# A change to a kernel

A Trainium2 kernel in raw Bass. Each change is traced through the code before it is run; then its result is given, and at the end why.

## The inputs

From the reference program:

~~~python
D_MODEL = 1024
BATCH = 1
SEQ = 512
DEPTH = 1
DEC_BATCH = 8
DEC_SEQ = 8
PAST_LEN = 1024
PAGE_SIZE = 128
H_NSA = 8
DK = 64
G_KV = 2
HPG = H_NSA // G_KV
KV_SLOTS = 4
CMP_STRIDE = 16
CMP_BLOCK = 2 * CMP_STRIDE
SLC_BLOCK = 64
N_SELECT = 16
WINDOW = 512
Q_BLOCK = 128
H_GLA = 4
DK_GLA = 64
DV_GLA = 128
GATE_RANK = 16
GATE_TAU = 16.0
GLA_CHUNK = 64
N_BUCKETS = 32
MAX_DISTANCE = 128
PEER_HEADS = 8
N_KEYS = 128
N_EXPERTS = N_KEYS * N_KEYS
PEER_QDIM = 256
PEER_TOPK = 16
PEER_BLOCK = 128
EPS = 1e-6
NEG = -1e30
FORCE = 1e4
IN_SIZES = (H_NSA * DK,) + (G_KV * DK,) * 6 + (3 * H_NSA, H_GLA * DK_GLA, H_GLA * DK_GLA, H_GLA * DV_GLA, GATE_RANK, H_GLA * DV_GLA)
D_IN = sum(IN_SIZES)
D_MIX = H_NSA * DK + H_GLA * DV_GLA
kernel_name = 'hybrid_nsa_gla_peer_step'
~~~

The reference program's inputs, by name, type and shape:

~~~text
x_prompt: float32 [1, 512, 1024]
x_sample: float32 [8, 8, 1024]
cache_kv: float32 [80, 128, 4, 2, 64]
cache_win: float32 [8, 512, 2, 2, 64]
state_gla: float32 [8, 4, 64, 128]
page_table: int32 [8, 8]
norm1_g: float32 [1024]
w_in: float32 [1024, 2856]
qn_g: float32 [64]
kn_cmp_g: float32 [64]
kn_slc_g: float32 [64]
kn_win_g: float32 [64]
cmp_w_pos: float32 [2, 2, 32]
cmp_proj: float32 [2, 2, 64, 64]
rel_bias: float32 [32, 8]
nsa_gate_b: float32 [24]
nsa_out_g: float32 [512]
gla_a_up: float32 [16, 256]
gla_a_b: float32 [256]
gla_out_g: float32 [128]
w_out: float32 [1024, 1024]
norm2_g: float32 [1024]
peer_wq: float32 [1024, 2048]
peer_qn_g: float32 [256]
peer_k1: float32 [8, 128, 128]
peer_k2: float32 [8, 128, 128]
peer_u: float32 [16384, 1024]
peer_v: float32 [16384, 1024]
~~~

## The kernel

This version passes the check below. Parts that the changes do not touch are left out, as marked.

~~~python
from contextlib import ExitStack
import numpy as np
import concourse.bass as bass
from concourse import mybir
ALU = mybir.AluOpType
ACT = mybir.ActivationFunctionType
F32 = mybir.dt.float32
F32R = mybir.dt.float32r
BF16 = mybir.dt.bfloat16
I32 = mybir.dt.int32
U32 = mybir.dt.uint32
X = mybir.AxisListType.X
P = 128
D = 1024
KD = D // P
SEQ = 512
DEC_B, DEC_T = 8, 8
NT = SEQ // P + 1
TOK = NT * P
NTOK = SEQ + DEC_B * DEC_T
PAST, PAGE = 1024, 128
NPAGE = PAST // PAGE
H, DK, G, HPG = 8, 64, 2, 4
STRIDE = 16
NSUB = PAGE // STRIDE
WIN = 512
HG, DKG, DVG, RANK = 4, 64, 128, 16
TAU = 16.0
NB, MAXD = 32, 128
PH, NKEY, PQ, TOPK = 8, 128, 256, 16
# ... lines 31 to 33 left out
SIZES = dict(q=H * DK, kc=G * DK, vc=G * DK, ks=G * DK, vs=G * DK, kw=G * DK, vw=G * DK, gate=3 * H,
             qg=HG * DKG, kg=HG * DKG, vg=HG * DVG, al=RANK, rg=HG * DVG)
# ... lines 36 to 41 left out
DMAX = PAST + DEC_T - 1
LVEC = DMAX + P + 1
class Shared:
    pass
def part(S, name, lo=0, hi=NT):
# ... lines 47 to 49 left out
def sb(nc, ctx, name, shape, dt=F32):
    return ctx.enter_context(nc.sbuf_tensor(name, shape, dt))
def load_start(nc, S):
# ... lines 53 to 55 left out
    with nc.Block() as block:
        @block.sync
        def _(sp):
# ... lines 59 to 61 left out
            sp.dma_start(S.ident[:], S.c_ident[:, :]).then_inc(s_in, 16)
# ... lines 63 to 71 left out
def norm_transposed(nc, S, tag, x, xn, gain, out_T):
    with ExitStack() as ctx:
        stat = sb(nc, ctx, f"{tag}_stat", [P, 2, NT])
        gcol = sb(nc, ctx, f"{tag}_gcol", [P, KD])
        s_g = nc.alloc_semaphore(f"{tag}_gain_loaded")
# ... lines 77 to 81 left out
        s_ev = nc.alloc_semaphore(f"{tag}_chunk_moved")
        with nc.Block() as block:
            @block.sync
            def _(sp):
                with nc.allow_non_contiguous_dma(reason="1024 gains, one per partition and chunk"):
                    sp.dma_start(gcol[:], gain.rearrange("(k p) -> p k", p=P)).then_inc(s_g, 16)
            @block.scalar
            def _(act):
# ... lines 90 to 95 left out
                act.wait_ge(s_g, 16)
                for k in range(KD):
                    act.wait_ge(s_tr, k + 1)
                    act.activation(out_T[:, k, :], S.ps2[:, k % 4, 0:TOK], ACT.Copy,
                                   scale=gcol[:, k:k + 1]).then_inc(s_ev, 1)
# ... lines 101 to 110 left out
            def _(pe):
                pe.wait_ge(s_xn, NT)
                for k in range(KD):
                    if k >= 4:
                        pe.wait_ge(s_ev, k - 3)
                    for t in range(NT):
                        last = pe.transpose(S.ps2[:, k % 4, t * P:(t + 1) * P], xn[:, t, k * P:(k + 1) * P], S.ident[:])
                    last.then_inc(s_tr, 1)
def project_in(nc, S):
    with ExitStack() as ctx:
# ... lines 121 to 131 left out
        with nc.Block() as block:
            @block.tensor
            def _(pe):
                pe.wait_ge(s_w, 16 * KD)
                with pe.Fori(0, PCH) as c:
                    for t in range(NT):
                        pe.wait_ge(s_free, c * NT + t + 1)
                        for k in range(KD):
                            mm = pe.matmul(S.ps[:, t, 0:PCW], hT[:, k, t * P:(t + 1) * P],
                                           w[:, k, bass.ds(c * PCW, PCW)], start=(k == 0), stop=(k == KD - 1))
                        mm.then_inc(s_mm, 1)
            @block.vector
            def _(dve):
                dve.sem_inc(s_free, NT)
                with dve.Fori(0, PCH) as c:
                    for t in range(NT):
                        dve.wait_ge(s_mm, c * NT + t + 1)
                        dve.tensor_copy(S.pj[:, t, bass.ds(c * PCW, PCW)], S.ps[:, t, 0:PCW]).then_inc(s_free, 1)
def head_norms(nc, S):
    with ExitStack() as ctx:
        sq = sb(nc, ctx, "qk_sq", [P, NT, 12, DK])
        ms = sb(nc, ctx, "qk_ms", [P, NT, 12])
        rs = sb(nc, ctx, "qk_rs", [P, NT, 12])
        gb = sb(nc, ctx, "gate_b", [P, 3 * H])
        s_gb = nc.alloc_semaphore("gate_bias_loaded")
# ... lines 157 to 169 stand in the diff
                sp.dma_start(S.kv_prompt[0].rearrange("(t p) a g d -> p t (a g d)", p=P), kv(0, 4)).then_inc(s_out, 16)
                sp.dma_start(S.kv_sample.rearrange("b t a g d -> (b t) (a g d)"), kv(4, 5)[0:64, 0, :]).then_inc(s_out, 16)
                sp.dma_start(S.win_prompt[0].rearrange("(t p) a g d -> p t (a g d)", p=P), wv(0, 4)).then_inc(s_out, 16)
                sp.dma_start(S.win_sample[:, 0:WIN - DEC_T].rearrange("b t a g d -> b (t a g d)"),
                             S.cache_win[:, DEC_T:WIN].rearrange("b t a g d -> b (t a g d)")).then_inc(s_out, 16)
# ... lines 175 to 181 stand in the diff
                    v = src.rearrange("p t (h d) -> p t h d", d=DK)
                    dve.tensor_tensor(sq[:, :, lo:hi, :], v, v, ALU.mult)
                dve.drain()
                dve.tensor_reduce(ms[:], sq[:], X, ALU.add)
                dve.drain()
# ... lines 187 to 190 left out
                dve.tensor_tensor(S.gates[:], part(S, "gate"),
                                  gb[:].unsqueeze(1).to_broadcast([P, NT, 3 * H]), ALU.add).then_inc(s_zg, 1)
                dve.wait_ge(s_rs, 1)
                for lo, hi, src in ((0, 8, q), (8, 10, ks), (10, 12, kw)):
                    v = src.rearrange("p t (h d) -> p t h d", d=DK)
                    dve.tensor_tensor(sq[:, :, lo:hi, :], v,
                                      rs[:, :, lo:hi].unsqueeze(3).to_broadcast([P, NT, hi - lo, DK]), ALU.mult)
# ... lines 198 to 202 left out
                for i, lo, dst in ((1, 8, ks), (2, 10, kw)):
                    dve.tensor_tensor(dst.rearrange("p t (h d) -> p t h d", d=DK), sq[:, :, lo:lo + 2, :],
                                      S.gains[:, i:i + 1, :].unsqueeze(1).to_broadcast([P, NT, 2, DK]), ALU.mult)
                dve.drain().then_inc(s_fin, 1)
            @block.scalar
            def _(act):
# ... lines 209 to 226 stand in the diff
        s_rv = nc.alloc_semaphore("bias_vec_stored")
        s_t = nc.alloc_semaphore("bias_tiles_loaded")
        s_tr = nc.alloc_semaphore("qk_block_transposed")
        s_ea = nc.alloc_semaphore("qk_even_block_moved")
        s_ed = nc.alloc_semaphore("qk_odd_block_moved")
        s_gl = nc.alloc_semaphore("sample_gates_loaded")
        s_gs = nc.alloc_semaphore("sample_gates_stored")
        s_fl = nc.alloc_semaphore("bias_rows_flipped")
        s_fe = nc.alloc_semaphore("bias_rows_moved")
        scuts = [(a, min(a + 512, PAST + DEC_T)) for a in range(0, PAST + DEC_T, 512)]
        NFLIP = H + len(scuts)
        cuts = [(a, min(a + 512, LVEC)) for a in range(0, LVEC, 512)]
        sources = [S.qp[:, :, j * P:(j + 1) * P] for j in range(4)] + [part(S, "ks"), part(S, "kw")]
        targets = [S.qT[:, j, :] for j in range(4)] + [S.ksT[:], S.kwT[:]]
# ... lines 241 to 258 stand in the diff
                sp.dma_start(flipped[:], bass.AP(S.rv_t, DMAX - 384 - (P - 1), [[1, P], [LVEC, H], [1, 512]])).then_inc(s_t, 16)
                for bb in range(2):
                    for h in range(H):
                        lo = bb * 64 + h * DEC_T
                        sp.dma_start(sflip[lo:lo + DEC_T, :],
                                     bass.AP(S.rv_t, h * LVEC + DMAX - PAST - (DEC_T - 1),
# ... lines 265 to 277 stand in the diff
                dve.wait_ge(s_mm, 1)
                for i, (a, b) in enumerate(cuts):
                    dve.tensor_copy(vec[:, a:b], S.ps[0:H, 5 + i, 0:b - a])
                dve.drain().then_inc(s_vec, 1)
                dve.tensor_tensor(S.w16[:].rearrange("p a b n -> p (a b) n"),
                                  wpos[:].rearrange("p a b -> p (a b)").unsqueeze(2).to_broadcast([P, 8, NSUB]),
                                  msub[:].unsqueeze(1).to_broadcast([P, 8, NSUB]), ALU.mult)
                for i in (1, 3, 5):
                    dve.wait_ge(s_tr, i + 1)
                    dve.tensor_copy(targets[i], S.ps2[:, i % 2, 0:TOK]).then_inc(s_ed, 1)
                for i in range(NFLIP):
                    dve.wait_ge(s_fl, i + 1)
                    dst = S.toep[:, i, :] if i < H else S.sbias[:, scuts[i - H][0]:scuts[i - H][1]]
                    dve.tensor_copy(dst, S.ps[:, i % 2, 0:dst.shape[-1]]).then_inc(s_fe, 1)
            @block.scalar
            def _(act):
                for i in (0, 2, 4):
                    act.wait_ge(s_tr, i + 1)
                    act.activation(targets[i], S.ps2[:, i % 2, 0:TOK], ACT.Copy).then_inc(s_ea, 1)
            @block.tensor
            def _(pe):
                pe.wait_ge(s_neg, 1)
                pe.wait_ge(s_c, 16 * (7 + NSUB))
                for i, (a, b) in enumerate(cuts):
                    mm = pe.matmul(S.ps[0:H, 5 + i, 0:b - a], relb[:], onehot[:, a:b], start=True, stop=True)
                mm.then_inc(s_mm, 1)
                for i, src in enumerate(sources):
                    if i >= 2:
                        pe.wait_ge(s_ed if i % 2 else s_ea, i // 2)
                    for t in range(NT):
                        tr = pe.transpose(S.ps2[:, i % 2, t * P:(t + 1) * P], src[:, t, :], S.ident[:])
                    tr.then_inc(s_tr, 1)
                pe.wait_ge(s_t, 16 * (1 + 2 * H))
                pe.wait_ge(s_ea, 3)
                pe.wait_ge(s_ed, 3)
                for i in range(NFLIP):
                    if i >= 2:
                        pe.wait_ge(s_fe, i - 1)
                    src = flipped[:, i, :] if i < H else sflip[:, scuts[i - H][0]:scuts[i - H][1]]
                    pe.matmul(S.ps[:, i % 2, 0:src.shape[-1]], flips[:, 0 if i < H else 1, :], src,
                              start=True, stop=True).then_inc(s_fl, 1)
def prompt_compress(nc, S):
    N, T = 31, 4
    with ExitStack() as ctx:
# ... lines 322 to 331 left out
        with nc.Block() as block:
            @block.tensor
            def _(pe):
# ... lines 335 to 348 left out
                pe.transpose(S.ps[:, 3, 0:N], kc[:].rearrange("p g e -> p (g e)"), S.ident[0:N, 0:N]).then_inc(s_pe, 1)
# ... lines 350 to 376 left out
def prompt_attention(nc, S):
# ... lines 378 to 380 left out
    with ExitStack() as ctx:
# ... lines 382 to 386 left out
        s_q = nc.alloc_semaphore("pa_query_ready")
# ... lines 388 to 397 left out
        with nc.Block() as block:
            @block.tensor
            def _(pe):
# ... lines 401 to 407 left out
                def turn(j, u):
# ... lines 409 to 412 left out
                    for k0 in range(0, width(u), P):
                        n = min(P, width(u) - k0)
                        tr = pe.transpose(S.ps[0:n, 2 + u % 2, k0:k0 + P], p[:, u % 2, k0:k0 + n], S.ident[:])
                    tr.then_inc(s_tr, 1)
# ... lines 417 to 431 left out
                with pe.Fori(0, HPG) as j:
                    pe.wait_ge(s_q, j + 1)
# ... lines 434 to 441 left out
            def _(dve):
                def logits(j, u):
                    t, g, kind = units[u]
                    w = width(u)
                    if kind == "cmp":
                        lo = 415 - P * t
# ... lines 448 to 475 left out
                with dve.Fori(0, HPG) as j:
                    dve.tensor_copy(q[:], S.qT[:, bass.ds(j, 1), 0:SEQ].rearrange("p a n -> p (a n)")).then_inc(s_q, 1)
# ... lines 478 to 484 left out
            def _(act):
                with act.Fori(0, HPG) as j:
                    for k in range(NU + 1):
# ... lines 488 to 494 left out
                        if k >= 1:
# ... lines 496 to 501 left out
                            act.activation(pT[0:n, u % 2, 0:w], S.ps[0:n, 2 + u % 2, 0:w], ACT.Copy).then_inc(s_pt, 1)
def settle(pe, S):
    pe.transpose(S.ps[:, 2, 384:512], S.ident[:], S.ident[:])
def sample_attention(nc, S):
    NC, K1, KW = 63, PAST + DEC_T, WIN + DEC_T
    NSLC = 17
    with ExitStack() as ctx:
# ... lines 509 to 513 left out
        kT = sb(nc, ctx, "sa_kT", [P, 2, K1])
# ... lines 515 to 547 left out
        with nc.Block() as block:
            @block.sync
            def _(sp):
                sp.dma_start(pt[:], S.page_table.rearrange("b n -> (b n)").unsqueeze(0)).then_inc(m["pages_loaded"], 16)
                sp.wait_ge(m["pages_loaded"], 16)
                with sp.Fori(0, 2) as rr:
                    for par in range(2):
                        s_ld = m["even_loaded"] if par == 0 else m["odd_loaded"]
                        sp.wait_ge(m["round_read"], rr * 2 + par + 1)
                        for bb in range(2):
                            b = rr * 4 + par * 2 + bb
                            for n in range(NPAGE):
                                page = sp.value_load(pt[0:1, bass.ds(b * NPAGE + n, 1)], min_val=0,
                                                     max_val=S.cache_kv.shape[0] - 1)
                                sp.dma_start(kv[:, par, bb, n, :],
                                             S.cache_kv[bass.ds(page, 1)].rearrange("a p s g d -> p (a s g d)")).then_inc(s_ld, 16)
                            sp.dma_start(wn[:, par, bb, :, :],
                                         S.cache_win[bass.ds(b, 1)].rearrange("a (n p) s g d -> p (a n) (s g d)", p=P)).then_inc(s_ld, 16)
                            sp.dma_start(vn[:, par, bb, 0, :],
                                         S.kv_sample[bass.ds(b, 1), :, 3].rearrange("a t g d -> t (a g d)")).then_inc(s_ld, 16)
                            sp.dma_start(vn[:, par, bb, 1, :],
                                         S.win_sample[bass.ds(b, 1), WIN - DEC_T:WIN, 1].rearrange("a t g d -> t (a g d)")).then_inc(s_ld, 16)
            @block.tensor
            def _(pe):
                with pe.Fori(0, 2) as rr:
                    for par in range(2):
# ... lines 574 to 583 left out
                        for f in range(6):
# ... lines 585 to 587 left out
                            for i in range(4):
                                src = (kv[:, par, bb, part3 * 4 + i, 2 * P:3 * P] if part3 < 2 else wn[:, par, bb, i, 0:P])
                                tr = pe.transpose(S.ps[:, 4 + f % 2, i * P:(i + 1) * P], src, S.ident[:])
                            tr.then_inc(m["bank_transposed"], 1)
# ... lines 592 to 602 left out
                        for bb in range(2):
                            tr = pe.transpose(S.ps[:, 4, bb * P:bb * P + NC], kc[:, bb].rearrange("p g e -> p (g e)"),
                                              S.ident[0:NC, 0:NC])
                        tr.then_inc(m["kc_transposed"], 1)
# ... lines 607 to 621 left out
                        pe.matmul(S.ps[:, 6, 0:NC], S.grp[:], lc[:], start=True, stop=True).then_inc(m["group_summed"], 1)
                        pe.transpose(S.ps[0:NC, 4, 256:384], lc[:], S.ident[:]).then_inc(m["cmp_turned"], 1)
                        pe.wait_ge(m["exp_ready"], r1)
                        for f in range(4):
# ... lines 626 to 630 left out
                            if f < 3:
                                for i in range(4):
                                    src = ls[:, (4 * f + i) * P:(4 * f + i + 1) * P] if f < 2 else lw[:, i * P:(i + 1) * P]
                                    tr = pe.transpose(bank[:, i * P:(i + 1) * P], src, S.ident[:])
                            else:
                                pe.transpose(bank[0:DEC_T, 0:P], ls[:, PAST:K1], S.ident[:])
                                tr = pe.transpose(bank[0:DEC_T, P:2 * P], lw[:, WIN:KW], S.ident[:])
                            tr.then_inc(m["turn_bank"], 1)
# ... lines 639 to 656 left out
            def _(dve):
                dve.sem_inc(m["round_read"], 2)
                dve.memset(pext[:], 0.0)
                with dve.Fori(0, 2) as rr:
                    for par in range(2):
# ... lines 662 to 735 left out
                        for f in (1, 3):
                            dve.wait_ge(m["turn_bank"], (rr * 2 + par) * 4 + f + 1)
                            dve.wait_ge(m["turn_moved"], (rr * 2 + par) * 4 + f)
                            if f == 1:
                                dve.tensor_copy(kT[:, 0, 512:PAST], S.ps[:, 5, :]).then_inc(m["turn_moved"], 1)
                            else:
                                dve.tensor_copy(pTn[:].rearrange("p a n -> p (a n)"), S.ps[0:DEC_T, 5, 0:256]).then_inc(m["turn_moved"], 1)
# ... lines 743 to 754 left out
            def _(act):
                with act.Fori(0, 2) as rr:
                    for par in range(2):
                        r1 = rr * 2 + par + 1
                        for f in range(6):
# ... lines 760 to 762 left out
                            act.activation(dst, S.ps[:, 4 + f % 2, :], ACT.Copy).then_inc(m["bank_moved"], 1)
# ... lines 764 to 770 left out
                        for f in (0, 2):
                            act.wait_ge(m["turn_bank"], (rr * 2 + par) * 4 + f + 1)
                            if f == 0:
                                act.activation(kT[:, 0, 0:512], S.ps[:, 4, :], ACT.Copy).then_inc(m["turn_moved"], 1)
                            else:
                                act.wait_ge(m["turn_moved"], (rr * 2 + par) * 4 + f)
                                act.activation(wT[:, 0, 0:WIN], S.ps[:, 4, :], ACT.Copy).then_inc(m["turn_moved"], 1)
# ... lines 778 to 791 left out
def gla_inputs(nc, S):
    with ExitStack() as ctx:
# ... lines 794 to 806 left out
        with nc.Block() as block:
# ... lines 808 to 818 left out
            def _(pe):
                for t in range(NT):
                    tr = pe.transpose(S.ps2[0:RANK, 0, t * P:(t + 1) * P],
                                      S.pj[:, t, COL["al"]:COL["al"] + RANK], S.ident[:])
                tr.then_inc(s_tr, 1)
                for i, (_, c) in enumerate(blocks):
                    if i >= 1:
                        pe.wait_ge(s_mv, i + 1)
                    for t in range(NT):
                        tr = pe.transpose(S.ps2[:, 1, t * P:(t + 1) * P], S.pj[:, t, c:c + P], S.ident[:])
                    tr.then_inc(s_tr, 1)
# ... lines 830 to 835 left out
            def _(dve):
                dve.wait_ge(s_tr, 1)
                dve.tensor_copy(alT[:], S.ps2[0:RANK, 0, 0:TOK]).then_inc(s_mv, 1)
                for i, (dst, _) in enumerate(blocks):
                    dve.wait_ge(s_tr, i + 2)
                    dve.tensor_copy(dst, S.ps2[:, 1, 0:TOK]).then_inc(s_mv, 1)
# ... lines 842 to 860 left out
def gla_chunks(nc, S):
    GRP, NG, CLAMP, QS = 8, P // 8, 40.0, DKG ** -0.5
    with ExitStack() as ctx:
# ... lines 864 to 889 left out
        s_out = nc.alloc_semaphore("gc_states_stored")
# ... lines 891 to 952 left out
        with nc.Block() as block:
            @block.vector
            def _(dve):
# ... lines 956 to 984 left out
                for a in range(2):
                    g2 = S.gs[:, a].rearrange("p b v -> p (b v)")
                    dve.tensor_tensor(g2, g2, S.ps2[:, a, :] if a == 0 else S.ps2[:, 3, :], ALU.add)
# ... lines 988 to 994 left out
            def _(pe):
# ... lines 996 to 1010 left out
                for h in range(HG):
                    a, r = h // 2, slice(64 * (h % 2), 64 * (h % 2) + 64)
                    pe.matmul(S.ps[:, h, 2 * P:3 * P], at[:, h, :], S.pj[:, CH, V + h * DVG:V + (h + 1) * DVG], start=True, stop=False)
                    for b in range(DEC_B):
                        mm = pe.matmul(S.ps[:, h, 2 * P:3 * P], qb[r, a, b, :], S.gs[r, a, b, :], start=False, stop=(b == DEC_B - 1))
                mm.then_inc(s_o, 1)
                for a in range(2):
                    pe.wait_ge(s_vb, a + 1)
                    out = S.ps2[:, 0, :] if a == 0 else S.ps2[:, 3, :]
# ... lines 1020 to 1024 left out
            @block.sync
            def _(sp):
                sp.wait_ge(s_sv, CH)
                sp.dma_start(S.gla_prompt[0].rearrange("(a h) k v -> (h k) a v", a=2), st[:]).then_inc(s_out, 16)
                sp.wait_ge(s_new, 1)
# ... lines 1030 to 1035 stand in the diff
        gain = sb(nc, ctx, "gf_gain", [P, DVG])
        st = sb(nc, ctx, "gf_st", [P, 2, NT, HG])
        s_ld = nc.alloc_semaphore("gf_loaded")
        s_inv = nc.alloc_semaphore("gf_inverse_ready")
        s_rt = nc.alloc_semaphore("gf_root_ready")
# ... lines 1041 to 1068 left out
def mix_out(nc, S):
    with ExitStack() as ctx:
        w = sb(nc, ctx, "w_out_sb", [P, KD, D])
        mixT = sb(nc, ctx, "mixT", [P, KD, TOK])
        gcol = sb(nc, ctx, "mo_gain", [P, KD])
        st = sb(nc, ctx, "mo_st", [P, 2, NT])
        junk = sb(nc, ctx, "mo_junk", [P, H * DK])
        s_w = nc.alloc_semaphore("mo_loaded")
        s_g = nc.alloc_semaphore("mo_gains_loaded")
# ... lines 1078 to 1083 left out
        s_ev = nc.alloc_semaphore("mo_chunk_moved")
        s_mm = nc.alloc_semaphore("mo_bank_ready")
        s_free = nc.alloc_semaphore("mo_bank_free")
        with nc.Block() as block:
            @block.sync
            def _(sp):
                with nc.allow_non_contiguous_dma(reason="512 gains, one per partition and chunk"):
                    sp.dma_start(gcol[:, 0:4], S.nsa_out_g.rearrange("(k p) -> p k", p=P)).then_inc(s_g, 16)
# ... lines 1092 to 1097 left out
            def _(act):
# ... lines 1099 to 1104 left out
                act.wait_ge(s_g, 16)
                for k in range(KD):
                    act.wait_ge(s_tr, k + 1)
                    act.activation(mixT[:, k, :], S.ps2[:, k % 4, 0:TOK], ACT.Copy,
                                   scale=gcol[:, k:k + 1] if k < 4 else 1.0).then_inc(s_ev, 1)
            @block.vector
            def _(dve):
# ... lines 1112 to 1122 left out
                with dve.Fori(0, 2) as c:
                    for t in range(NT):
                        dve.wait_ge(s_mm, c * NT + t + 1)
                        x = S.x1[:, t, bass.ds(c * 512, 512)]
                        dve.tensor_tensor(x, S.ps[:, t, :], x, ALU.add).then_inc(s_free, 1)
            @block.tensor
            def _(pe):
                pe.wait_ge(s_xn, 1)
                for k in range(KD):
                    if k >= 4:
                        pe.wait_ge(s_ev, k - 3)
                    for t in range(NT):
                        tr = pe.transpose(S.ps2[:, k % 4, t * P:(t + 1) * P], S.mix[:, t, k * P:(k + 1) * P], S.ident[:])
                    tr.then_inc(s_tr, 1)
                pe.wait_ge(s_ev, KD)
                pe.wait_ge(s_w, 16 * (KD + 2))
                with pe.Fori(0, 2) as c:
                    for t in range(NT):
                        pe.wait_ge(s_free, c * NT + t + 1)
                        for k in range(KD):
                            mm = pe.matmul(S.ps[:, t, :], mixT[:, k, t * P:(t + 1) * P], w[:, k, bass.ds(c * 512, 512)],
                                           start=(k == 0), stop=(k == KD - 1))
                        mm.then_inc(s_mm, 1)
ROWS = [P] * (NT - 1) + [DEC_B * DEC_T]
GONE = -3e38
def peer_select(nc, S):
    HALF = PQ // 2
    with ExitStack() as ctx:
        wq = sb(nc, ctx, "ps_wq", [P, 2, KD, PQ])
        kk = sb(nc, ctx, "ps_keys", [P, 2, 2, HALF])
        kT = sb(nc, ctx, "ps_keysT", [P, 2, NKEY])
        gcol = sb(nc, ctx, "ps_gain", [P, 2])
        qg = sb(nc, ctx, "ps_qg", [P, 2, NTOK])
        sq = sb(nc, ctx, "ps_sq", [P, 2, NTOK])
# ... lines 1157 to 1166 left out
        cab = sb(nc, ctx, "ps_cab", [P, 2, NT, TOPK], U32)
        caf = sb(nc, ctx, "ps_caf", [P, 2, NT, TOPK])
        hot = sb(nc, ctx, "ps_hot", [P, NT * TOPK, TOPK])
        s_g = nc.alloc_semaphore("ps_gain_loaded")
        s_ld = [nc.alloc_semaphore("ps_even_head_loaded"), nc.alloc_semaphore("ps_odd_head_loaded")]
# ... lines 1172 to 1178 stand in the diff
        s_rt = nc.alloc_semaphore("ps_root_ready")
        s_sc = nc.alloc_semaphore("ps_scores_summed")
        s_sv = nc.alloc_semaphore("ps_scores_moved")
        score = S.ps[:, 4:7, :].rearrange("p a (b n) -> p (a b) n", b=2)
        with nc.Block() as block:
            @block.sync
            def _(sp):
                with nc.allow_non_contiguous_dma(reason="256 gains, one per partition and half"):
                    sp.dma_start(gcol[:], S.peer_qn_g.rearrange("(a p) -> p a", p=P)).then_inc(s_g, 16)
                with sp.Fori(0, PH // 2) as i:
                    for par in range(2):
                        h = i * 2 + par
                        sp.wait_ge(s_sv, h + 1)
                        sp.dma_start(wq[:, par], S.peer_wq[:, bass.ds(h * PQ, PQ)].rearrange("(k p) n -> p k n", p=P)).then_inc(s_ld[par], 16)
                        sp.dma_start(kk[:, par, 0], S.peer_k1[bass.ds(h, 1)].rearrange("a k d -> (a k) d")).then_inc(s_ld[par], 16)
                        sp.dma_start(kk[:, par, 1], S.peer_k2[bass.ds(h, 1)].rearrange("a k d -> (a k) d")).then_inc(s_ld[par], 16)
            @block.tensor
            def _(pe):
                with pe.Fori(0, PH // 2) as i:
                    for par in range(2):
                        n = i * 2 + par + 1
                        pe.wait_ge(s_ld[par], (i + 1) * 48)
                        for a in range(2):
                            for lo, hi in ((0, SEQ), (SEQ, NTOK)):
# ... lines 1203 to 1220 stand in the diff
                                mm = pe.matmul(score[0:m, t, a * NKEY:(a + 1) * NKEY], qg[:, a, t * P:t * P + m], kT[:, a],
                                               start=True, stop=True)
# ... lines 1223 to 1231 stand in the diff
            def _(dve):
                for buf in (rs, sc, sc2, val, idf, cand, cand2, best):
                    dve.memset(buf[:], 0.0)
                dve.memset(idx[:], 0)
# ... lines 1236 to 1250 stand in the diff
                    dve.drain()
                    dve.reciprocal(rs[:, 0, 0:NT - 1], rs[:, 0, 0:NT - 1])
                    dve.reciprocal(rs[0:ROWS[-1], 0, NT - 1:NT], rs[0:ROWS[-1], 0, NT - 1:NT])
                    dve.drain().then_inc(s_iv, 1)
                def head(h, more):
# ... lines 1256 to 1274 left out
                    dve.tensor_copy(S.best[:, :, bass.ds(h, 1), :].rearrange("p t h k -> p t (h k)"), best[:])
# ... lines 1276 to 1278 left out
                    for a in range(2):
# ... lines 1280 to 1285 left out
                        dve.tensor_reduce(S.sel[:, a, :, bass.ds(h, 1), :].rearrange("p t h k -> p t (h k)"), h4, X, ALU.add)
# ... lines 1287 to 1305 left out
def peer_gates(nc, S):
    with ExitStack() as ctx:
# ... lines 1308 to 1312 left out
        s_ev = nc.alloc_semaphore("pg_block_moved")
        b3 = S.best[:].rearrange("p t h k -> p (t h) k")
        srcs = [S.sel[:, 0], S.sel[:, 1], S.best[:]]
        with nc.Block() as block:
            @block.vector
            def _(dve):
# ... lines 1319 to 1325 left out
                for i in range(3):
                    dve.wait_ge(s_tr, i + 1)
                    dve.tensor_copy(S.selT[:, i, :], S.ps2[:, i, 0:NTOK]).then_inc(s_ev, 1)
# ... lines 1329 to 1333 left out
            def _(pe):
                pe.wait_ge(s_gt, 1)
                for i, src in enumerate(srcs):
                    for t in range(NT):
                        tr = pe.transpose(S.ps2[:, i, t * P:(t + 1) * P], src[:, t].rearrange("p h k -> p (h k)"), S.ident[:])
                    tr.then_inc(s_tr, 1)
NBLK = 64
BLOCKS = NTOK // NBLK
def peer_gate_matrix(nc, S):
    STEP = 8
    ITS = NBLK // (2 * STEP)
    with ExitStack() as ctx:
# ... lines 1346 to 1351 left out
        s_ev = nc.alloc_semaphore("gm_bank_moved")
        s_st = [nc.alloc_semaphore(f"gm_block{i}_stored") for i in range(3)]
        with nc.Block() as block:
            @block.vector
            def _(dve):
                dve.sem_inc(s_mm, 4)
                with dve.Fori(0, NTOK // (2 * STEP)) as i:
                    for par in range(2):
# ... lines 1360 to 1363 left out
                        for j in range(STEP):
                            n = m * STEP + j
                            dve.tensor_scalar(o2[:, par, j], S.iota[:], S.selT[:, 1, bass.ds(n, 1)],
                                              S.selT[:, 2, bass.ds(n, 1)], ALU.is_equal, ALU.mult).then_inc(s_o2, 1)
# ... lines 1368 to 1381 left out
            def _(act):
                act.sem_inc(s_ev, 4)
                with act.Fori(0, BLOCKS // 3) as b:
                    for part in range(3):
                        act.wait_ge(s_st[part], b * 16 + 16)
                        with act.Fori(0, ITS) as i:
                            for q in range(4):
                                act.wait_ge(s_mm, (b * 3 + part) * 4 * ITS + i * 4 + q + 5)
                                act.activation(gt[:, part, :, bass.ds(i * 2 * STEP + q * 4, 4)],
                                               S.ps[:, q, :].rearrange("p (j n) -> p n j", j=4), ACT.Copy).then_inc(s_ev, 1)
# ... lines 1392 to 1402 left out
def peer_experts(nc, S):
    GS = 2
    NG = NKEY // GS
    HALF = NTOK // 2
    PASSES = [(0, 0), (0, 1), (1, 0)]
    with ExitStack() as ctx:
# ... lines 1409 to 1433 left out
        s_out = nc.alloc_semaphore("y_stored")
# ... lines 1435 to 1440 left out
        with nc.Block() as block:
            @block.sync
            def _(sp):
                def load(gr, par):
                    sp.dma_start(u[:, par], u_v[:, bass.ds(gr * GS, GS), :]).then_inc(s_u[par], 16)
                    sp.dma_start(g[:, par].rearrange("p b s n -> p b (s n)"),
                                 S.gm_dram[:, :, bass.ds(gr * GS, GS), :].rearrange("b p s n -> p b (s n)")).then_inc(s_u[par], 16)
                    sp.dma_start(v[:, par], v_v[:, bass.ds(gr * GS, GS), :]).then_inc(s_v[par], 16)
# ... lines 1449 to 1459 left out
                sp.dma_start(S.y_prompt[0].rearrange("(t p) d -> p t d", p=P), S.x1[:, 0:NT - 1, :]).then_inc(s_out, 16)
                sp.dma_start(S.y_sample.rearrange("b t d -> (b t) d"), S.x1[0:64, NT - 1, :]).then_inc(s_out, 16)
                sp.wait_ge(s_out, 32)
            @block.tensor
            def _(pe):
                def turn(n, par, s):
                    pe.wait_ge(s_ul, n * 2 + 1)
                    for k in range(KD):
                        tr = pe.transpose(S.ps[:, k // 4, (k % 4) * P:(k % 4 + 1) * P], u[:, par, s, k * P:(k + 1) * P], S.ident[:])
                        if k % 4 == 3:
                            tr.then_inc(s_tr, 1)
# ... lines 1471 to 1517 left out
            def _(act):
                def high(n, slot):
                    for half in range(2):
                        act.wait_ge(s_tr, n * 2 + half + 1)
                        act.activation(uT[:, slot, 0, half * 4:half * 4 + 4, :].rearrange("p k n -> p (k n)"),
                                       S.ps[:, half, :], ACT.Copy).then_inc(s_uh, 1)
                def group(gr, par, fills, free, last=False):
                    for s in range(GS):
# ... lines 1526 to 1537 left out
                        act.activation(vs[:, par, 0, s, :], v[:, par, s, :], ACT.Copy).then_inc(s_vh, 1)
                act.sem_inc(s_ge, 1)
                act.activation(hs[:, 0], S.h2T[:, :, 0:NTOK], ACT.Copy).then_inc(s_hh, 1)
# ... lines 1541 to 1556 left out
            def _(dve):
# ... lines 1558 to 1591 left out
                dve.tensor_tensor(hs[:, 1], S.h2T[:, :, 0:NTOK], hs[:, 0].bitcast(F32), ALU.subtract).then_inc(s_hl, 1)
# ... lines 1593 to 1599 left out
def constants():
# ... lines 1601 to 1612 left out
    misc = np.zeros((P, 40), np.float32)
# ... lines 1614 to 1621 left out
    flips = np.stack([np.eye(P)[::-1], np.kron(np.eye(P // 8), np.eye(8)[::-1])]).astype(np.float32)
# ... lines 1623 to 1636 left out
SCRATCH = [("rv", (H, LVEC)), ("gate", (DEC_B * DEC_T, 3 * H)), ("gm", (BLOCKS, P, NKEY, NBLK)), ("osa", (DEC_B, DEC_T, H, DK))]
def program(nc, S):
    with ExitStack() as ctx:
        S.ident = sb(nc, ctx, "ident", [P, P])
        S.ones = sb(nc, ctx, "ones", [P, 1])
        S.gains = sb(nc, ctx, "gains", [P, 4, DK])
        S.gates = sb(nc, ctx, "gates", [P, NT, 3 * H])
        S.ps = ctx.enter_context(nc.psum_tensor("ps", [P, 8, 512], F32))
        S.ps2 = S.ps[:].rearrange("p (a b) n -> p a (b n)", b=2)
        S.iota = sb(nc, ctx, "iota", [P, NKEY])
        S.mix = sb(nc, ctx, "mix", [P, NT, D])
        S.onsa, S.ogla = S.mix[:, :, 0:H * DK], S.mix[:, :, H * DK:D]
        S.x = S.mix
        with ExitStack() as c0:
            token_mixers(nc, S, c0)
        S.x1 = sb(nc, ctx, "x1", [P, NT, D])
        mix_out(nc, S)
        S.h2T = sb(nc, ctx, "h2T", [P, KD, TOK])
        norm_transposed(nc, S, "norm2", S.x1, S.mix, S.norm2_g, S.h2T)
        with ExitStack() as c0:
            S.selT = sb(nc, c0, "selT", [P, 3, NTOK])
# ... lines 1658 to 1665 left out
def token_mixers(nc, S, ctx):
    S.pj = sb(nc, ctx, "pj", [P, NT, D_IN])
    load_start(nc, S)
    project_in(nc, S)
    with ExitStack() as c2:
        S.qT = sb(nc, c2, "qT", [P, 4, TOK])
        S.ksT = sb(nc, c2, "ksT", [P, TOK])
        S.kwT = sb(nc, c2, "kwT", [P, TOK])
        S.cproj = sb(nc, c2, "cproj", [P, 2, DK])
        S.grp = sb(nc, c2, "grp", [P, P])
        S.misc = sb(nc, c2, "misc", [P, 40])
        S.w16 = sb(nc, c2, "w16", [P, 4, 2, NSUB])
        S.sbias = sb(nc, c2, "sbias", [P, PAST + DEC_T])
        S.grow = sb(nc, c2, "grow", [P, 4, 3])
        with ExitStack() as c3:
            S.toep = sb(nc, c3, "toep", [P, H, 512])
            S.vc = sb(nc, c3, "vc", [32, P])
# ... lines 1683 to 1688 stand in the diff
            prompt_attention(nc, S)
        sample_attention(nc, S)
    with ExitStack() as c2:
        S.gq = sb(nc, c2, "gq", [P, 2, TOK])
        S.gk = sb(nc, c2, "gk", [P, 2, TOK])
        S.gb = sb(nc, c2, "gb", [P, 2, TOK])
        S.gs = sb(nc, c2, "gs", [P, 2, DEC_B, DVG])
        S.gmask = sb(nc, c2, "gmask", [P, 2, P])
        S.seqof = sb(nc, c2, "seqof", [P, DEC_B])
# ... lines 1698 to 1700 left out
def kernel(**inputs):
# ... lines 1702 to 1709 left out
    S = Shared()
    (S.x_prompt, S.x_sample, S.cache_kv, S.cache_win, S.state_gla, S.page_table, S.norm1_g, S.w_in, S.qn_g,
     S.kn_cmp_g, S.kn_slc_g, S.kn_win_g, S.cmp_w_pos, S.cmp_proj, S.rel_bias, S.nsa_gate_b, S.nsa_out_g,
     S.gla_a_up, S.gla_a_b, S.gla_out_g, S.w_out, S.norm2_g, S.peer_wq, S.peer_qn_g, S.peer_k1, S.peer_k2,
     S.peer_u, S.peer_v) = (dram[n] for n in INPUTS)
    (S.c_reset, S.c_gmask, S.c_seqof, S.c_flips, S.c_ident, S.c_bucket, S.c_sub, S.c_group, S.c_misc, S.c_iota) = (dram[n] for n in CONSTANTS)
    (S.y_prompt, S.y_sample, S.kv_prompt, S.kv_sample, S.win_prompt, S.win_sample, S.gla_prompt, S.gla_sample) = (nc.dram_tensor("out_" + n, shape, F32, kind="ExternalOutput").ap() for n, shape in OUTPUTS)
    (S.rv_t, S.gate_t, S.gm_t, S.osa_t) = (nc.dram_tensor(n, shape, F32, kind="Internal") for n, shape in SCRATCH)
    S.rv_dram = S.rv_t.ap()
    S.gate_dram = S.gate_t.ap()
    S.gm_dram = S.gm_t.ap()
    S.osa_dram = S.osa_t.ap()
# ... lines 1722 to 1724 left out
~~~

## The check

Each version is built for the chip and then run in the instruction-level simulator with its race detector on. The run must end, and the outputs must be finite and agree with the reference within bounds. A version can fail by a data race, a semaphore race, a deadlock, NaN or inf, wrong values, a read of memory that it has not written, or a refusal by the build. The simulator fills memory that was never written with NaN and refuses most reads of bytes that still belong to an earlier tile.

## Change 1, to the kernel above

~~~diff
--- before.py
+++ after.py
@@ -157,13 +157,14 @@
         s_inv = nc.alloc_semaphore("qk_inverse_ready")
         s_rs = nc.alloc_semaphore("qk_rstd_ready")
         s_zg = nc.alloc_semaphore("gate_logits_ready")
-        s_out = nc.alloc_semaphore("kv_out_written")
+        s_out = S.s_kv_out = nc.alloc_semaphore("kv_out_written")
         s_fin = nc.alloc_semaphore("qk_normed")
         q, ks, kw = part(S, "q"), part(S, "ks"), part(S, "kw")
         with nc.Block() as block:
             @block.sync
             def _(sp):
                 sp.dma_start(gb[:], S.nsa_gate_b.partition_broadcast(P)).then_inc(s_gb, 16)
+                setup_loads(nc, S, sp)
                 sp.wait_ge(s_fin, 1)
                 kv = lambda lo, hi: S.pj[:, lo:hi, COL["kc"]:COL["kc"] + 512]
                 wv = lambda lo, hi: S.pj[:, lo:hi, COL["kw"]:COL["kw"] + 256]
@@ -175,7 +176,6 @@
                 for b in range(DEC_B):
                     sp.dma_start(S.win_sample[b, WIN - DEC_T:WIN].rearrange("t a g d -> t (a g d)"),
                                  wv(4, 5)[b * DEC_T:(b + 1) * DEC_T, 0, :]).then_inc(s_out, 16)
-                sp.wait_ge(s_out, 16 * (4 + DEC_B))
             @block.vector
             def _(dve):
                 for lo, hi, src in ((0, 8, q), (8, 10, ks), (10, 12, kw)):
@@ -209,18 +209,35 @@
                 act.wait_ge(s_inv, 1)
                 act.activation(rs[:], ms[:], ACT.Sqrt).then_inc(s_rs, 1)
                 act.wait_ge(s_zg, 1)
+                act.activation(S.gate_hj[:].rearrange("p (h j) -> p j h", j=3),
+                               S.gates[:, NT - 1, :].rearrange("p (j h) -> p j h", j=3), ACT.Sigmoid)
+                act.drain()
                 act.activation(S.gates[:], S.gates[:], ACT.Sigmoid)
+def setup_buffers(nc, S, ctx):
+    S.relb = sb(nc, ctx, "relb", [NB + 1, H])
+    S.onehot = sb(nc, ctx, "bucket_onehot", [NB + 1, LVEC])
+    S.wpos = sb(nc, ctx, "wpos", [P, 4, 2])
+    S.msub = sb(nc, ctx, "msub", [P, NSUB])
+    S.flips = sb(nc, ctx, "flips", [P, 2, P])
+    S.s_bias_in = nc.alloc_semaphore("bias_inputs_loaded")
+def setup_loads(nc, S, sp):
+    sp.dma_start(S.relb[0:NB, :], S.rel_bias[:, :]).then_inc(S.s_bias_in, 16)
+    sp.dma_start(S.onehot[:], S.c_bucket[:, :]).then_inc(S.s_bias_in, 16)
+    sp.dma_start(S.msub[:], S.c_sub[:, :]).then_inc(S.s_bias_in, 16)
+    sp.dma_start(S.cproj[:, :, :], S.cmp_proj.rearrange("k g d e -> (g d) k e")).then_inc(S.s_bias_in, 16)
+    sp.dma_start(S.grp[:], S.c_group[:, :]).then_inc(S.s_bias_in, 16)
+    sp.dma_start(S.misc[:], S.c_misc[:, :]).then_inc(S.s_bias_in, 16)
+    sp.dma_start(S.flips[:], S.c_flips.rearrange("a p n -> p a n")).then_inc(S.s_bias_in, 16)
+    with nc.allow_non_contiguous_dma(reason="position weights, one per partition"):
+        for r in range(NSUB):
+            sp.dma_start(S.wpos[r * STRIDE:(r + 1) * STRIDE, :, :],
+                         S.cmp_w_pos.rearrange("k g (h j) -> j (k g) h", j=STRIDE)).then_inc(S.s_bias_in, 16)
 def attention_setup(nc, S):
     with ExitStack() as ctx:
-        relb = sb(nc, ctx, "relb", [NB + 1, H])
-        onehot = sb(nc, ctx, "bucket_onehot", [NB + 1, LVEC])
         vec = sb(nc, ctx, "bias_vec", [H, LVEC])
-        wpos = sb(nc, ctx, "wpos", [P, 4, 2])
-        msub = sb(nc, ctx, "msub", [P, NSUB])
         flipped = sb(nc, ctx, "toep_flipped", [P, H, 512])
         sflip = sb(nc, ctx, "sbias_flipped", [P, PAST + DEC_T])
-        flips = sb(nc, ctx, "flips", [P, 2, P])
-        s_c = nc.alloc_semaphore("bias_inputs_loaded")
+        relb, onehot, wpos, msub, flips, s_c = S.relb, S.onehot, S.wpos, S.msub, S.flips, S.s_bias_in
         s_neg = nc.alloc_semaphore("mask_row_set")
         s_mm = nc.alloc_semaphore("bias_vec_summed")
         s_vec = nc.alloc_semaphore("bias_vec_ready")
@@ -241,18 +258,7 @@
         with nc.Block() as block:
             @block.sync
             def _(sp):
-                sp.dma_start(relb[0:NB, :], S.rel_bias[:, :]).then_inc(s_c, 16)
-                sp.dma_start(onehot[:], S.c_bucket[:, :]).then_inc(s_c, 16)
-                sp.dma_start(msub[:], S.c_sub[:, :]).then_inc(s_c, 16)
-                sp.dma_start(S.cproj[:, :, :], S.cmp_proj.rearrange("k g d e -> (g d) k e")).then_inc(s_c, 16)
-                sp.dma_start(S.grp[:], S.c_group[:, :]).then_inc(s_c, 16)
-                sp.dma_start(S.misc[:], S.c_misc[:, :]).then_inc(s_c, 16)
-                sp.dma_start(flips[:], S.c_flips.rearrange("a p n -> p a n")).then_inc(s_c, 16)
-                with nc.allow_non_contiguous_dma(reason="position weights, one per partition"):
-                    for r in range(NSUB):
-                        sp.dma_start(wpos[r * STRIDE:(r + 1) * STRIDE, :, :],
-                                     S.cmp_w_pos.rearrange("k g (h j) -> j (k g) h", j=STRIDE)).then_inc(s_c, 16)
-                sp.dma_start(S.gate_dram[:, :], S.gates[0:64, 4, :]).then_inc(s_gs, 16)
+                sp.dma_start(S.gate_dram[:, :], S.gate_hj[0:64, :]).then_inc(s_gs, 16)
                 sp.wait_ge(s_vec, 1)
                 sp.dma_start(S.rv_dram[:, :], vec[:]).then_inc(s_rv, 16)
                 sp.wait_ge(s_rv, 16)
@@ -265,13 +271,13 @@
                                              [[1, DEC_T], [1, PAST + DEC_T]])).then_inc(s_t, 16)
                 sp.wait_ge(s_gs, 16)
                 with nc.allow_non_contiguous_dma(reason="24 gates of each sample token to their rows"):
-                    for r in range(4):
-                        for bb in range(2):
-                            for h in range(H):
-                                lo = bb * 64 + h * DEC_T
-                                sp.dma_start(S.grow[lo:lo + DEC_T, r, :],
-                                             bass.AP(S.gate_t, (2 * r + bb) * DEC_T * 24 + h, [[24, DEC_T], [8, 3]])).then_inc(s_gl, 16)
-                sp.wait_ge(s_gl, 16 * 8 * H)
+                    for bb in range(2):
+                        for h in range(H):
+                            lo = bb * 64 + h * DEC_T
+                            sp.dma_start(S.grow[lo:lo + DEC_T, :, :],
+                                         bass.AP(S.gate_t, bb * DEC_T * 24 + 3 * h,
+                                                 [[24, DEC_T], [2 * DEC_T * 24, 4], [1, 3]])).then_inc(s_gl, 16)
+                sp.wait_ge(s_gl, 16 * 2 * H)
             @block.vector
             def _(dve):
                 dve.memset(relb[NB:NB + 1, :], NEG).then_inc(s_neg, 1)
@@ -1030,6 +1036,7 @@
                 for a in range(2):
                     sp.dma_start(S.gla_sample.rearrange("b (a h) k v -> a (h k) b v", a=2)[a], S.gs[:, a]).then_inc(s_out, 16)
                 sp.wait_ge(s_out, 48)
+                sp.wait_ge(S.s_kv_out, 16 * (4 + DEC_B))
 def gla_finish(nc, S):
     with ExitStack() as ctx:
         sq = sb(nc, ctx, "gf_sq", [P, NT, HG * DVG])
@@ -1172,7 +1179,6 @@
         s_q = nc.alloc_semaphore("ps_query_summed")
         s_qg = nc.alloc_semaphore("ps_query_scaled")
         s_sq = nc.alloc_semaphore("ps_squares_ready")
-        s_kt = nc.alloc_semaphore("ps_keys_transposed")
         s_ke = nc.alloc_semaphore("ps_keys_moved")
         s_ss = nc.alloc_semaphore("ps_squares_summed")
         s_iv = nc.alloc_semaphore("ps_inverse_ready")
@@ -1203,18 +1209,17 @@
                                 for k in range(KD):
                                     mm = pe.matmul(S.ps2[:, a, lo:hi], wq[:, par, k, a * HALF:(a + 1) * HALF],
                                                    S.h2T[:, k, lo:hi], start=(k == 0), stop=(k == KD - 1))
-                        mm.then_inc(s_q, 1)
+                        for a in range(2):
+                            tr = pe.transpose(S.ps[:, 1, (a + 2) * P:(a + 3) * P], kk[:, par, a], S.ident[:])
+                        tr.then_inc(s_q, 1)
                         pe.wait_ge(s_sv, n + 1)
-                        for a in range(2):
-                            tr = pe.transpose(S.ps[:, 7, a * P:(a + 1) * P], kk[:, par, a], S.ident[:])
-                        tr.then_inc(s_kt, 1)
-                        pe.wait_ge(s_ke, n)
                         pe.wait_ge(s_sq, n)
                         for t, m in enumerate(ROWS):
                             for a in range(2):
                                 mm = pe.matmul(S.ps[0:m, 7, 256 + t:257 + t], sq[:, a, t * P:t * P + m], S.ones[:],
                                                start=(a == 0), stop=(a == 1))
                         mm.then_inc(s_ss, 1)
+                        pe.wait_ge(s_ke, n)
                         pe.wait_ge(s_qg, n)
                         for t, m in enumerate(ROWS):
                             for a in range(2):
@@ -1223,9 +1228,14 @@
                         mm.then_inc(s_sc, 1)
             @block.scalar
             def _(act):
+                act.wait_ge(s_g, 16)
                 with act.Fori(0, PH) as h:
                     act.wait_ge(s_q, h + 1)
                     act.activation(sq[:], S.ps2[:, 0:2, 0:NTOK], ACT.Square).then_inc(s_sq, 1)
+                    for a in range(2):
+                        act.activation(qg[:, a, :], S.ps2[:, a, 0:NTOK], ACT.Copy, scale=gcol[:, a:a + 1])
+                    act.drain().then_inc(s_qg, 1)
+                    act.activation(kT[:], S.ps[:, 1, 256:512].rearrange("p (a n) -> p a n", a=2), ACT.Copy).then_inc(s_ke, 1)
                     act.wait_ge(s_iv, h + 1)
                     act.activation(rs[:, 1, :], rs[:, 0, :], ACT.Sqrt).then_inc(s_rt, 1)
             @block.vector
@@ -1236,15 +1246,7 @@
                 dve.memset(ci[:], 0)
                 dve.drain()
                 dve.sem_inc(s_sv, 2)
-                dve.wait_ge(s_g, 16)
                 def query(h):
-                    dve.wait_ge(s_q, h + 1)
-                    dve.wait_ge(s_sq, h + 1)
-                    for a in range(2):
-                        dve.tensor_scalar(qg[:, a, :], S.ps2[:, a, 0:NTOK], gcol[:, a:a + 1], None, ALU.mult)
-                    dve.drain().then_inc(s_qg, 1)
-                    dve.wait_ge(s_kt, h + 1)
-                    dve.tensor_copy(kT[:], S.ps[:, 7, 0:256].rearrange("p (a n) -> p a n", a=2)).then_inc(s_ke, 1)
                     dve.wait_ge(s_ss, h + 1)
                     for rows, t0, t1 in ((P, 0, NT - 1), (ROWS[-1], NT - 1, NT)):
                         dve.tensor_scalar(rs[0:rows, 0, t0:t1], S.ps[0:rows, 7, 256 + t0:256 + t1], 1.0 / PQ, EPS, ALU.mult, ALU.add)
@@ -1683,6 +1685,8 @@
             S.kcT = sb(nc, c3, "kcT", [P, 32])
             with ExitStack() as c4:
                 S.qp = sb(nc, c4, "qp", [P, NT, H * DK])
+                S.gate_hj = sb(nc, c4, "gate_hj", [P, 3 * H])
+                setup_buffers(nc, S, c4)
                 head_norms(nc, S)
                 attention_setup(nc, S)
             prompt_compress(nc, S)
~~~

### Trace

1. The hunks, in order.
 - head_norms: `s_out` is also named `S.s_kv_out`; `setup_loads` is issued on SP after the `gb` load.
 - head_norms: `sp.wait_ge(s_out, 16 * (4 + DEC_B))` is removed.
 - head_norms, ScalarE: a permuted Sigmoid into `S.gate_hj`, then a drain, before the in-place Sigmoid.
 - `setup_buffers` and `setup_loads` are new; they own relb, onehot, wpos, msub, flips and `s_bias_in`.
 - attention_setup: those buffers, that semaphore and their loads leave; `gate_dram` is stored from `gate_hj`; the `grow` loads go from 64 to 16.
 - gla_chunks: a wait on `S.s_kv_out` is added.
 - peer_select: key transposes move to bank 1 columns 256:512; `s_kt` goes; qg and kT are made by ScalarE.
 - token_mixers: `gate_hj` and `setup_buffers` are allocated in `c4`.

2. Do the early loads meet their waits? `setup_loads` issues relb, onehot, msub, cproj, grp, misc and flips, seven, plus eight for wpos. PE waits `16 * (7 + NSUB)` = 240 = 15 * 16. The mask row `relb[NB:NB + 1]` is partition 32 and the load writes partitions 0 to 31, so they are disjoint. The w16 product on VectorE follows `s_mm`, which PE raises only after the 240. The buffers live in `c4`, which spans both functions. This closes.

3. Space: the new residents during head_norms are onehot 1160 * 4 = 4640 bytes, flips 1024, and under 300 for the rest. The large tiles there are pj 57120, mix 20480, toep 16384, sq 15360, and qT and qp 10240 each; growth is far below the limit.

4. Is the gate permutation right? The old source offset is `(2 * r + bb) * DEC_T * 24 + h` with `[8, 3]`, so a row is j*8 + h. `gate_hj` stores h*3 + j. The new pattern starts at `bb * 192 + 3 * h` with steps 24 for the token, `2 * DEC_T * 24` = 384 for r, and 1 for j. For r = 3, bb = 1, h = 7, token 7: 192 + 21 + 168 + 1152 = 1533 = 63*24 + 21. Token row (6+1)*8+7 = 63 agrees. Sixteen loads are met by `16 * 2 * H` = 256. The destination keeps partitions in dim 0, as the Trainium skill's DMA page requires. The source `gates` is read before being overwritten in place, with `act.drain()` between. Values are right.

5. peer_select banks. NTOK = 576, so `ps2[:, 0]` uses bank 0 and bank 1 columns 0:64; `ps2[:, 1]` uses bank 2 and bank 3 columns 0:64. The keys go to bank 1 columns 256:384 and 384:512, disjoint. Does a transpose's start flag harm the query sums? Both query groups are closed by then, and the Trainium skill's PSUM page says the flag clears bits, not data. `s_q` rides on the last transpose, and matmuls complete in program order, so ScalarE sees all sums.

6. peer_select trips. Head 0: PE raises `s_q` to 1, passes `s_sv >= 2` after VectorE's `sem_inc(s_sv, 2)`, waits `s_sq >= 1`, writes bank 7, raises `s_ss`, waits `s_ke >= 1` and `s_qg >= 1`, then writes banks 4 to 6. ScalarE raises `s_sq`, `s_qg` (by drain), then `s_ke`, and only then waits `s_iv`. VectorE needs only `s_ss`. No cycle. Head 1: PE overwrites banks 0 to 3 only after head 0's `s_ke` and `s_qg`, so ScalarE has left them. ScalarE rewrites qg, sq and kT only after `s_q >= 2`, which follows head 0's score matmuls on PE. A middle head, n = 5: the bank 7 write waits `s_sv >= 6`, so head 4's scores were moved. Head 7 (n = 8) waits 9, given by 2 + 7. The earlier kk read needs only `s_ld`; the reload of that parity waits for `s_sv` after the head's scores. The gain is covered by `act.wait_ge(s_g, 16)`, and a [P, 1] scale with Copy is legal on ScalarE. Lines inside `head` are left out and unchanged. This section closes.

7. The removed wait on `kv_out_written`. Twelve DMAs raise it: prompt kv, sample kv, prompt window, sample window from cache, and eight window tails; 192 in all. The new wait is `16 * (4 + DEC_B)` = 192, so the count is right. The source `S.pj` lives until token_mixers ends, and gla_chunks lies inside that span. No printed line rewrites the kc to vw columns after `s_fin`.

8. Does anyone read the destinations before gla_chunks? sample_attention runs earlier and has, on SP, `sp.dma_start(vn[:, par, bb, 0, :], S.kv_sample[bass.ds(b, 1), :, 3]...)` and `S.win_sample[bass.ds(b, 1), WIN - DEC_T:WIN, 1]`. The bytes are written by `S.kv_sample... kv(4, 5)[0:64, 0, :]` and the eight tail stores. For rr = 0, par = 0, bb = 0 the read is b = 0, tokens 0 to 7, exactly rows the store writes; the last, b = 7, likewise. The waits in front of these reads are `pages_loaded` and `round_read`; neither is raised by the stores. `round_read` starts at 2 by VectorE, so the first two rounds pass at once.

9. Is there an indirect order? Both sides are on SP's queue, but the Trainium skill's DMA page says that two DMAs through one queue are not ordered for a write then a read, and that the completion semaphore is the ordering an author has. The semaphore write is strongly ordered per SDMA engine, though. The later `flipped` load spans 128 partitions, so 16 engines, and PE waits `s_t` to `16 * (1 + 2 * H)`, its full count. On silicon that drags earlier writes of those engines along and makes stale data unlikely. That is an accident of a different semaphore: no wait on `s_kv_out` stands between store and load. Whether the race detector credits such a chain is not shown. A Block boundary orders engines; no printed line makes it await DMAs whose semaphore is unwaited.

10. Weighing. Gates, counts, space and PSUM reuse close. The one open place is the DRAM read of `kv_sample` and `win_sample` in sample_attention, ahead of the only wait on `s_kv_out`. Values would most likely be right, so if a failure comes it is a report of unordered DRAM accesses. The indirect chain through `s_t` leaves real room for a pass. The forecast is a data race.

Verdict before the run: it fails with a data race (chance of passing: 42 in 100).

### Result

The version passed the check.

## Why change 1 passed

A near version failed with a data race:

~~~text
PsumBankConflict: PSUM bank conflict (core 0): Activation READ(ps) and the earlier PE WRITE(ps) both use PSUM bank 7, partitions 0-31, and nothing orders them: the earlier instruction is PE instruction #2126 and engine Activation is only synchronized with PE instructions through #2118.
Prior Instruction I-4493 :  PE Matmult out=[dt.float32@ps_set+3843:[[4096, 128], [1, 1]]] in=[dt.float32@ones_set:[[1, 128], [1, 1]], dt.float32@ps_sq_set+960:[[1152, 128], [1, 128]]] start_tensor_calc=False stop_tensor_calc=True tile_size=(128, 128) tile_position=(0, 0) 
[cut]
~~~

From that version to this one:

~~~diff
--- before.py
+++ after.py
@@ -1180,5 +1180,4 @@
         s_qg = nc.alloc_semaphore("ps_query_scaled")
         s_sq = nc.alloc_semaphore("ps_squares_ready")
-        s_kt = nc.alloc_semaphore("ps_keys_transposed")
         s_ke = nc.alloc_semaphore("ps_keys_moved")
         s_ss = nc.alloc_semaphore("ps_squares_summed")
@@ -1211,9 +1210,8 @@
                                     mm = pe.matmul(S.ps2[:, a, lo:hi], wq[:, par, k, a * HALF:(a + 1) * HALF],
                                                    S.h2T[:, k, lo:hi], start=(k == 0), stop=(k == KD - 1))
-                        mm.then_inc(s_q, 1)
+                        for a in range(2):
+                            tr = pe.transpose(S.ps[:, 1, (a + 2) * P:(a + 3) * P], kk[:, par, a], S.ident[:])
+                        tr.then_inc(s_q, 1)
                         pe.wait_ge(s_sv, n + 1)
-                        for a in range(2):
-                            tr = pe.transpose(S.ps[:, 7, a * P:(a + 1) * P], kk[:, par, a], S.ident[:])
-                        tr.then_inc(s_kt, 1)
                         pe.wait_ge(s_sq, n)
                         for t, m in enumerate(ROWS):
@@ -1238,6 +1236,5 @@
                         act.activation(qg[:, a, :], S.ps2[:, a, 0:NTOK], ACT.Copy, scale=gcol[:, a:a + 1])
                     act.drain().then_inc(s_qg, 1)
-                    act.wait_ge(s_kt, h + 1)
-                    act.activation(kT[:], S.ps[:, 7, 0:256].rearrange("p (a n) -> p a n", a=2), ACT.Copy).then_inc(s_ke, 1)
+                    act.activation(kT[:], S.ps[:, 1, 256:512].rearrange("p (a n) -> p a n", a=2), ACT.Copy).then_inc(s_ke, 1)
                     act.wait_ge(s_iv, h + 1)
                     act.activation(rs[:, 1, :], rs[:, 0, :], ACT.Sqrt).then_inc(s_rt, 1)
~~~

The easiest place to break was the key transposes' new position and ScalarE's read of them. PE now writes `S.ps[:, 1, (a + 2) * P:(a + 3) * P]` and puts `s_q` on the last transpose, before any bank 7 work. ScalarE reads bank 1 only after `act.wait_ge(s_q, h + 1)`. PE's next writes, the `sq` by `S.ones` matmuls, go to bank 7, which ScalarE no longer touches. PE returns to banks 0 to 3 in the next head, after `pe.wait_ge(s_ke, n)` and `pe.wait_ge(s_qg, n)`. Bank 1 columns 256:512 miss the query columns 0:64.

The near version left the transposes in bank 7 and had ScalarE copy `S.ps[:, 7, 0:256]`, while PE, held only by `s_sq`, went on to write columns from 256 of the same bank. The message names that pair: Activation READ and PE WRITE, bank 7, partitions 0-31, output `ps_set+3843` (7 * 512 + 256 + 3, so t = 3). Disjoint columns do not help: the Trainium skill's PSUM page counts a collision per bank and quadrant. The kernel before the change had `pe.wait_ge(s_ke, n)` ahead of those matmuls.

The early stores also passed: no wait on `s_kv_out` stands before the loads in sample_attention, yet the check reported no DRAM race.

The trace in hindsight. Steps 9 and 10 went wrong. Step 8 rightly found SP loading `S.kv_sample[bass.ds(b, 1), :, 3]` with no wait on `s_kv_out`, and step 10 made that the forecast. The forecast came down on the detector giving no credit for the strongly ordered semaphore writes that step 9 had itself described, a point that step 9 had left open. Printed code showed later DMAs on the same queue whose full counts are awaited before the loads: SP waits `s_gl` to `16 * 2 * H`, and `s_rv` and `s_gs` to 16. Step 9 used only PE's `s_t` wait and missed these direct ones. Likely one of them carries the order; no message says which. On a chip the order depends on which DMA engines each transfer uses: not run.

Step 6 reaches the right order with one wrong count: at n = 5 (head 4, counting from 0) `s_sv >= 6` is 2 + 4, so it shows that the scores of heads 0 to 3 were moved, not head 4's. That is still what the bank 7 write needs. Step 6 also never asked why the bank had moved. It listed the `s_ke` wait after the bank 7 matmuls without noting that only the move to bank 1 makes that placement safe.

To carry over. When a wait is moved below PE writes, check every other engine's access to that PSUM bank and quadrant, not only the same columns. For a removed DMA wait, list the later awaited DMAs of that queue, and how many DMA engines each uses, before calling the read unordered.
